# A change to a kernel

A Trainium2 kernel in raw Bass. Each change is traced through the code before it is run; then its result is given, and at the end why.

## The inputs

From the reference program:

~~~python
D_MODEL = 1024
BATCH = 1
SEQ = 256
DEPTH = 2
MLA_HEADS = 16
MLA_Q_RANK = 384
MLA_KV_RANK = 256
MLA_NOPE = 64
MLA_ROPE = 32
MLA_QK = MLA_NOPE + MLA_ROPE
MLA_V = 64
ROPE_THETA = 10000.0
Q_BLOCK = 128
GLA_HEADS = 4
GLA_DK = D_MODEL // 2 // GLA_HEADS
GLA_DV = D_MODEL // GLA_HEADS
GLA_GATE_RANK = 16
GLA_TAU = 16.0
GLA_CHUNK = 64
PEER_HEADS = 8
PEER_NKEYS = 128
PEER_EXPERTS = PEER_NKEYS * PEER_NKEYS
PEER_QDIM = 128
PEER_HALF = PEER_QDIM // 2
PEER_TOPK = 16
PEER_BLOCK = 128
NORM_EPS = 1e-6
N_MLA = (DEPTH + 1) // 2
N_GLA = DEPTH // 2
DEPTH_2 = 1
CHUNK = 64
D_CONV = 1024
CONV_WIDTH = 3
HEAD_DIM = 64
N_HEADS = 16
D_ATT = N_HEADS * HEAD_DIM
N_GROUPS = 4
EXPERTS_PER_GROUP = 8
N_EXPERTS = N_GROUPS * EXPERTS_PER_GROUP
TOP_K = 2
D_EXPERT = 512
MOE_BLOCK = 256
EPS = 1e-6
SPLITS = (D_CONV, D_CONV, D_CONV, D_ATT, D_ATT, D_ATT, N_HEADS, D_MODEL, D_MODEL)
D_IN_PROJ = sum(SPLITS)
_drawn_inputs = setup_inputs
def setup_inputs(seed=0):
    out = dict(first_inputs(seed))
    for name, value in second_inputs(seed + 1).items():
        if name != "x":
            out[name + "_2"] = value
    return out
def setup_inputs(seed=0):
    import zlib
    import numpy as np
    out = dict(_drawn_inputs(seed))
    spreads = {}
    factors = {'gla_b_g': 3.02, 'conv_b_2': 4.092, 'norm_final_g_2': 2.881}
    for name, (base, spread) in spreads.items():
        noise = np.random.default_rng([zlib.crc32(name.encode()), seed]).standard_normal(out[name].shape)
        drawn = base * np.exp(spread * noise) if base else spread * noise
        out[name] = __import__('jax').numpy.asarray(drawn.astype(out[name].dtype))
    for name, factor in factors.items():
        out[name] = (out[name] * factor).astype(out[name].dtype)
    return out
~~~

## The kernel

This version passes the check below. Parts that the changes do not touch are left out, as marked.

~~~python
import numpy as np
import concourse.bass as bass
from concourse import mybir
from contextlib import ExitStack
P = 128
S, D = 256, 1024
NT = S // P
KD = D // P
BANK = 512
EPS = 1e-6
NEG = -1e30
QR, KVR, ROPE, NOPE, DV = 384, 256, 32, 64, 64
H, QK = 16, NOPE + ROPE
HALF = ROPE // 2
GH, GDK, GDV, GR, CH = 4, 128, 256, 16, 64
# ... lines 16 to 20 left out
FH, FD = 16, 64
# ... lines 22 to 24 left out
GANG = P // SLOTS
QUADS = NE // GANG
PLACES = 8
NW, PIECE = 5, 2048
RU, RV = 9, 9
# ... lines 30 to 32 left out
NU = 4 * P
# ... lines 34 to 56 left out
def stage_jobs(stage, v):
# ... lines 58 to 67 left out
        return ["x0", "x1", "q0", "q1"] + [f"s{i}" for i in range(4)]
    if stage == "gla":
        return ["x0", "x1", "q", "k", "v0", "v1", "r0", "r1", "low", "gate", "kd", "at", "kv00", "kv01", "kv10",
                "kv11", "o0", "o1", "oT0", "oT1", "out0", "out1"]
    if stage == "mixa":
        return ["x00", "x01"]
# ... lines 74 to 80 stand in the diff
def attention_order(t):
    return [f"m{t}_{g}" for g in range(H // 2)]
def stage_steps(kind, stage, v):
    if kind == "dve":
        if stage == "mla":
            if v:
                return attention_order(1) + ["n1", "resid"]
            return (["xn", "cos_arg", "later_xn", "later_cos_arg", "lat", "qn", "kn", "later_lat"] + attention_order(0)
                    + ["n0", "later_qn", "resid"])
        if stage == "route":
            return (["xn", "later_kn", "shift0", "ready0"] if v == 0 else ["xn"]) + ["shift", "ready"]
        if stage == "gla":
            return ["xn", "abs", "b", "qd", "kd", "at", "state1", "on", "state2", "resid"]
# ... lines 94 to 100 stand in the diff
    if stage == "mla":
        return ([] if v else ["trig", "later_trig"]) + [f"e{v}_{g}" for g in range(H // 2)]
    if stage == "route":
        return ["exp0", "exp"] if v == 0 else ["exp"]
    if stage == "gla":
# ... lines 106 to 113 left out
    for key in STAGES:
# ... lines 115 to 122 left out
def banks():
    bank_of, before, used = {}, {}, [0] * NB
    for job, n in JOB.items():
        bank = min(range(stage_banks(*job[:2])), key=lambda b: used[b])
# ... lines 127 to 129 left out
BANK_OF, BANK_BEFORE = banks()
# ... lines 131 to 154 left out
def gather_order():
    order, n = [("u", n) for n in range(RU)] + [("v", n) for n in range(RV)], RV
    for m in range(RU, NU):
        order.append(("u", m))
        while n < NU and n + v_ahead(n) <= m:
            order.append(("v", n))
            n += 1
    return order + [("v", m) for m in range(n, NU)]
def row_targets():
    out, n = [0] * len(JOB), 0
    for g, beside in enumerate(BESIDE):
        n = g * P + LAG + 1 if g else 0
        for key in ([("route", 0)] if g == 0 else []) + beside:
            more = stage_rows(*key)
            for name in stage_jobs(*key):
                n += more.get(name, 0)
# ... lines 171 to 173 left out
SHARED = [NU - 1 - 2 * i for i in reversed(range(6))]
def summed(n):
    return n - sum(m < n for m in SHARED)
class Rows:
# ... lines 178 to 190 left out
    def close(self, g):
        self.until((g + 1) * P + LAG + (1 if g < 3 else 0))
def stage_pieces(stage, v):
# ... lines 194 to 208 left out
    if stage == "mix":
        out = []
        out += two("w_in_2", ["v01", "v11"], 5 * D)
        out.append(("w_in_2", 6 * D, FH, "f"))
        for m, c in (("cc", 1), ("cu", 2), ("cb", 0), ("q", 3), ("k", 4)):
            out += two("w_in_2", [f"{m}1", f"{m}3"], c * D)
        for m, c in (("gc", 6), ("ga", 7)):
            out += two("w_in_2", [f"{m}1", f"{m}3"], c * D + FH)
# ... lines 217 to 224 left out
PIECES = [(key, half) for key in STAGES for piece in stage_pieces(*key) for half in halves(*piece)]
def build(nc, a, out):
# ... lines 227 to 230 left out
    with ctx:
# ... lines 232 to 236 left out
        ident = sb("ident", [P, P])
        mask = sb("mask", [P, 2 * P])
        zeros, causal = mask[:, 0:P], mask[:, P:2 * P]
        ones = sb("ones", [P, P])
        before = sb("before", [P, P])
# ... lines 242 to 254 left out
        b_forget = sb("b_forget", [FH, 1])
        small = sb("small", [P, 256])
        rows = sb("rows", [P, (RU + RV) * D + NW * PIECE])
        ring = rows[:, (RU + RV) * D:].rearrange("p (s n) -> p s n", s=NW)
        u_rows = rows[:, 0:RU * D].rearrange("p (r d) -> p r d", r=RU)
        v_rows = rows[:, RU * D:(RU + RV) * D].rearrange("p (r d) -> p r d", r=RV)
        kept = sb("kept", [P, 6144])
        work = sb("work", [P, 8960])
# ... lines 263 to 270 left out
        def carve(region, at, *shape):
            n = int(np.prod(shape))
            v = region[:, at:at + n]
            if len(shape) == 2:
                v = v.rearrange("p (a b) -> p a b", a=shape[0])
            if len(shape) == 3:
                v = v.rearrange("p (a b c) -> p a b c", a=shape[0], b=shape[1])
            return v
# ... lines 279 to 291 left out
        l_xn, l_xT = carve(rows, 0, D), carve(rows, D, KD, P)
        l_q, l_lat, l_k = carve(rows, 0, H, QK), carve(rows, 2048, QR + KVR + ROPE), carve(rows, 2720, H, QK)
        l_cT = carve(rows, 4256, 5, P)
        p_down, p_out = carve(rows, 4256, KD, QR + KVR + ROPE), carve(rows, 9632, KD, D)
# ... lines 296 to 325 left out
        x_q, x_k = carve(work, 4112, KD, S), carve(work, 6160, KD, S)
        x_v = carve(rows, 8192, NT, D)
        x_oT = carve(rows, 10240, KD, S)
        x_cum, x_f = diag[:, 2:4, :].rearrange("p a b -> p (a b)"), carve(kept, 3072, S)
        x_cc, x_cb = carve(rows, 0, KD, S), carve(rows, 2048, KD, S)
# ... lines 331 to 337 stand in the diff
        x_out = [carve(work, 6144, D), carve(work, 4096, D)]
        hn = carve(work, 0, NT, D)
        e_xT = carve(work, 2048, KD, P)
        e_X = carve(work, 3072, 2, D)
        e_P = carve(work, 5120, NT, P)
# ... lines 343 to 377 left out
        filled = sem("filled")
        emptied = sem("emptied")
# ... lines 380 to 386 left out
        v_used = sem("v_used")
# ... lines 388 to 413 left out
        def heads_of(g):
            return [4 * (g // 2) + g % 2, 4 * (g // 2) + g % 2 + 2]
# ... lines 416 to 418 left out
        def piece_source(what, c0, n, k0, kn):
            if what[:-1].endswith("_gain"):
                return a[what.split("_")[0] + "_norm_g"][int(what[-1]):int(what[-1]) + 1, :].to_broadcast([P, D])
            if what == "mix_gain":
                return a["norm_mix_g_2"].to_broadcast([P, D])
# ... lines 424 to 426 left out
            if w is None:
# ... lines 428 to 436 left out
        def e_place(at):
            return (rows[:, 12288:16384], rows[:, 16384:20480], rows[:, 4096:8192], kept[:, 0:4096],
                    rows[:, 20480:24576], rows[:, 24576:28672], rows[:, 0:4096], rows[:, 8192:12288])[at % PLACES]
# ... lines 440 to 442 left out
        def e_here(eng, r, i, odd, m):
            for e in range(GANG):
                at = 3 * GANG * odd + GANG * m + e
                half = r * QUADS // 2 + i
                eng.wait_ge(e_w[at % PLACES], 16 * (3 * half + at // PLACES + 1))
        def load_matrix(eng, i, odd, m, e, cs=slice(0, None), here=None):
            w = (a["w_e_gate_2"], a["w_e_up_2"], a["w_e_down_2"])[m]
            src = w[bass.ds(GANG * (2 * i + odd) + e, 1), :, :].rearrange("e (p k) n -> p (e k) n", p=P)
            at = 3 * GANG * odd + GANG * m + e
            eng.dma_start(e_matrix(odd, m, e)[:, :, cs], src[:, :, cs]).then_inc(here or e_w[at % PLACES], 16)
        @block.sync
        def _(sp):
# ... lines 455 to 457 left out
            sp.dma_start(px[:, 1, :], a["attn_norm_g"][0:1, :].to_broadcast([P, D])).then_inc(first_gain_here, 16)
# ... lines 459 to 462 left out
            for n, (key, (what, c0, cols, last, k0, kn)) in enumerate(PIECES):
                if key == ("mix", 0) and PIECES[n - 1][0] != key:
                    sp.wait_ge(u_used, NU)
# ... lines 466 to 469 left out
                if n == NW - 1:
                    for i in range(2):
                        first_weight(p_out, a["mla_w_o"], i * KD // 2, (i + 1) * KD // 2).then_inc(out_here[i], 16)
                    sp.dma_start(e_rgain.unsqueeze(2), a["norm_ffn_g_2"].rearrange("o (k p) -> p k o", p=P), allow_slow_non_contiguous=True).then_inc(e_given, 16)
# ... lines 474 to 482 left out
            def load_four(r, i, odd):
                n = r * QUADS + 2 * i + odd
                last_four = isinstance(n, int) and n == QUADS - 1
                if isinstance(n, int) and n == 0:
                    for e in (3, 0, 1, 2):
                        first_free(GANG + e)
                        load_matrix(sp, i, odd, 1, e)
                    sp.dma_start(fin_gain, a["norm_final_g_2"].to_broadcast([P, D])).then_inc(fin_ready, 16)
                else:
                    sp.wait_ge(e_gu_filled, 2 * n)
                    for e in range(GANG):
                        load_matrix(sp, i, odd, 0, e)
                    sp.wait_ge(e_y_filled, 2 * n)
                    for e in range(GANG):
                        load_matrix(sp, i, odd, 1, e)
                sp.wait_ge(e_gu_filled, 2 * n + 1)
                if last_four:
                    for e in range(GANG):
                        load_matrix(sp, i, odd, 2, e, slice(0, BANK), e_half)
                for e in range(GANG):
                    load_matrix(sp, i, odd, 2, e, slice(BANK if last_four else 0, None))
# ... lines 504 to 521 left out
        def _(pool):
            pool.memset(ident[:], 0.0)
            pool.memset(causal, 0.0)
            pool.memset(ones[:], 1.0)
# ... lines 526 to 532 left out
            pool.affine_select(out=ident[:], in_=ident[:], compare_op=ALU.not_equal, fill=1.0, base=0,
                               pattern=[[-1, P]], channel_multiplier=1)
            pool.affine_select(out=causal, in_=causal, compare_op=ALU.is_ge, fill=-NEG, base=0,
# ... lines 536 to 538 left out
            second = rows[:, 0:CH]
            pool.affine_select(out=chunk_causal[:], in_=chunk_causal[:], compare_op=ALU.is_ge, fill=0.0, base=0,
                               pattern=[[1, CH]], channel_multiplier=-1)
            pool.affine_select(out=second, in_=ones[:, 0:CH], compare_op=ALU.is_ge, fill=0.0, base=CH,
# ... lines 543 to 560 left out
            def fetch_v(n):
# ... lines 562 to 564 left out
                elif n >= RV:
                    pool.wait_ge(v_used, summed(n - RV + 1))
# ... lines 567 to 577 left out
        def _(dve):
            links = [0]
            def link(ins):
                links[0] += 1
                ins.then_inc(dve_link, 1)
                dve.wait_ge(dve_link, links[0])
            def V(name, key):
                dve.sem_inc(dve_step, 1)
                done_names.append(key + (name,))
# ... lines 587 to 589 left out
            def got(key, name):
                last_got[0] = JOB[key + (name,)]
                rows_done.upto(last_got[0] - 1)
                dve.wait_ge(emptied, last_got[0])
# ... lines 594 to 602 left out
            def inverse_root(s, n):
                y, half = small[:, 80:80 + n], small[:, 100:100 + n]
                link(V_.tensor_scalar(half.bitcast(i32), s.bitcast(i32), 1, None, ALU.logical_shift_right))
                link(V_.tensor_scalar(y.bitcast(i32), half.bitcast(i32), -1.0, float(0x5f3759df), ALU.mult, ALU.add))
                for i in range(3):
                    link(V_.scalar_tensor_tensor(half, y, -0.5, y, ALU.mult, ALU.mult))
                    link(V_.tensor_tensor(half, half, s, ALU.mult))
                    link(V_.scalar_tensor_tensor(s if i == 2 else y, half, 1.5, y, ALU.add, ALU.mult))
            def norm(src, dst, gain):
                link(V_.tensor_tensor_reduce(out=dst, in0=src, in1=src, scale=1.0, scalar=0.0, op0=ALU.mult,
                                             op1=ALU.add, accum_out=small[:, 0:1]))
                rstd(0, 1, D)
                link(V_.scalar_tensor_tensor(dst, src, small[:, 0:1], gain, ALU.mult, ALU.mult))
            piece = [0]
            def gain_piece():
                n = next(i for i in range(piece[0], len(PIECES)) if "gain" in PIECES[i][1][0])
# ... lines 619 to 625 stand in the diff
                    low = small[:, 8 + 2 * (g % 2):10 + 2 * (g % 2)]
                    rows_done.upto(JOB[key + (f"S{t}_{g}",)] - 1)
                    if g >= 2:
# ... lines 629 to 636 stand in the diff
                    if g == divide_0_behind:
                        divide(key, 0, x_o[0])
            def divide(key, t, o):
                got(key, f"O{t}_7")
                den = small[:, 128 + H * t:128 + H * (t + 1)]
                o3 = o.rearrange("p (h d) -> p h d", h=H)
                link(V_.reciprocal(den, den))
                link(V_.tensor_tensor(o3, o3, den.unsqueeze(2).to_broadcast([P, H, DV]), ALU.mult))
# ... lines 645 to 664 left out
            def latents(lat, unread):
                for c, (o, n) in enumerate(((0, QR), (QR, KVR))):
                    last = V_.tensor_tensor_reduce(out=unread[:, o:o + n], in0=lat[:, o:o + n], in1=lat[:, o:o + n],
                                                   scale=1.0 / n, scalar=0.0, op0=ALU.mult, op1=ALU.add,
# ... lines 669 to 675 left out
            def key_rope(t, lat):
                rope, kr, kr_sum = lat[:, QR + KVR:], m_kr, small[:, 44:45]
                link(V_.tensor_tensor_reduce(out=kr, in0=rope, in1=rope, scale=1.0, scalar=0.0, op0=ALU.mult,
# ... lines 679 to 686 left out
                V_.tensor_tensor(kr[:, 0:HALF], m_krt[:, 0, :], m_krt[:, 1, :], ALU.subtract)
                link(V_.tensor_tensor(kr[:, HALF:], m_krt[:, 2, :], m_krt[:, 3, :], ALU.add))
            def query_norm(t, q):
# ... lines 690 to 693 left out
                link(V_.tensor_tensor(q, q, ss.unsqueeze(2).to_broadcast([P, H, QK]), ALU.mult))
                link(V_.tensor_tensor(q, q, qn_gain[:].unsqueeze(1).to_broadcast([P, H, QK]), ALU.mult))
                x1, x2 = q[:, :, NOPE:NOPE + HALF], q[:, :, NOPE + HALF:QK]
                sin, cos = (m_trig[t][:, j, :].unsqueeze(1).to_broadcast([P, H, HALF]) for j in (2, 3))
# ... lines 698 to 701 left out
                V_.tensor_tensor(x1, rope[:, 0], rope[:, 1], ALU.subtract)
                link(V_.tensor_tensor(x2, rope[:, 2], rope[:, 3], ALU.add))
            def key_norm(k, unread):
# ... lines 705 to 709 left out
                V_.tensor_tensor(k_nope, k_nope, ss.unsqueeze(2).to_broadcast([P, H, NOPE]), ALU.mult)
                link(V_.tensor_tensor(k[:, :, NOPE:QK], kr.unsqueeze(1).to_broadcast([P, H, ROPE]),
                                      ss.unsqueeze(2).to_broadcast([P, H, ROPE]), ALU.mult))
            def mla(t):
                key = ("mla", t)
                if t == 0:
# ... lines 716 to 743 left out
                    attend(key, 0, m_S, float(QK) ** -0.5)
# ... lines 745 to 750 left out
                else:
                    attend(key, 1, m_S, float(QK) ** -0.5)
# ... lines 753 to 775 left out
            def choose(key, first, end, ru, rp, gates, picks):
# ... lines 777 to 794 left out
                for dst, rows_of, n in ((wide, slice(0, WIDE), PK), (narrow, slice(WIDE, PK), NARROW)):
                    full = list(dst.shape)
                    last = V_.tensor_tensor(dst, val[:, :, 0, rows_of].unsqueeze(3).to_broadcast(full),
                                            val[:, :, 1, 0:n].unsqueeze(2).to_broadcast(full), ALU.add)
# ... lines 799 to 803 left out
                link(V_.tensor_tensor(gt, r_best[:, heads], r_best[:, heads, 0:1].to_broadcast([P, n_heads, PK]), ALU.subtract))
# ... lines 805 to 816 left out
                link(V_.tensor_tensor(sel[:, 1, :], digit[:, 2, :], digit[:, 3, :], ALU.subtract))
                idf = r_idf.rearrange("p (h c) k -> p h c k", c=2)[:, heads]
                ranks = ((slice(0, 8), 8), (slice(8, PK), PK))
                for c in range(2):
                    ab = sel[:, c, :].rearrange("p (h k) -> p h k", h=n_heads)
                    got_ab = ab_of[:, c, :].rearrange("p (h k) -> p h k", h=n_heads)
                    for ks, n in ranks:
                        full = [P, n_heads, 8, n]
                        last = V_.tensor_tensor(t4[:, :, ks, 0:n], ab[:, :, ks].unsqueeze(3).to_broadcast(full),
                                                iota16[:, 0:n].unsqueeze(1).unsqueeze(1).to_broadcast(full), ALU.is_equal)
                    link(last)
                    rows_after(FIRST_STEPS + 1 + 3 * c, 17 + 3 * c, 22)
                    for ks, n in ranks:
                        last = V_.tensor_tensor(t4[:, :, ks, 0:n], t4[:, :, ks, 0:n],
                                                idf[:, :, c, 0:n].unsqueeze(2).to_broadcast([P, n_heads, 8, n]), ALU.mult)
# ... lines 832 to 846 left out
                link(V_.tensor_tensor(gt, gt, den.unsqueeze(2).to_broadcast([P, n_heads, PK]), ALU.mult))
                V("ready0" if early else "ready", key)
            def row(n):
                if n >= P + LAG and (n - LAG) % P == 0:
                    add_experts((n - LAG) // P - 1)
                if n < NU:
# ... lines 853 to 861 left out
                    V_.tensor_tensor_reduce(out=u, in0=u, in1=tokens, scale=1.0, scalar=0.0, op0=ALU.mult,
                                            op1=ALU.add, accum_out=hid[:, r:r + 1]).then_inc(u_used, 1)
                n -= LAG - LEAD - BLK
                if n >= BLK and n % BLK == 0 and n <= NU:
# ... lines 866 to 869 left out
                    if n < NU:
                        return
                    dve.wait_ge(wgt_ready, NU // BLK)
# ... lines 873 to 878 left out
            def add_experts(g):
                t = g % 2
                dve.wait_ge(v_used, summed((g + 1) * P))
# ... lines 882 to 886 left out
            def gla(t):
# ... lines 888 to 894 left out
                V("abs", key)
                part(2, 8)
                dve.wait_ge(act_step, STEP["act"][key + ("ln",)])
                link(V_.scalar_tensor_tensor(g_z, g_z, 0.0, g_e, ALU.min, ALU.subtract))
                link(V_.tensor_scalar(g_z, g_z, 1.0 / TAU, None, ALU.mult))
                for hh in range(GH):
                    for c in range(2):
                        cs = slice(c * CH, (c + 1) * CH)
                        last = V_.tensor_tensor_scan(g_b[:, hh, cs], ones[:, 0:CH], g_z[:, hh, cs], 0.0, ALU.mult, ALU.add)
# ... lines 904 to 915 left out
                link(V_.scalar_tensor_tensor(g_at, g_at, 3e38, chunk_causal[:].unsqueeze(1).to_broadcast([P, GH, CH]),
# ... lines 917 to 920 left out
                for hh in range(GH):
                    last = V_.scalar_tensor_tensor(g_mid[:, hh, :], g_state[:, hh, :], g_eb[:, hh, CH - 1:CH], kv[0][:, hh, :],
# ... lines 923 to 935 left out
                link(V_.tensor_tensor(o3, o3, ss.unsqueeze(2).to_broadcast([P, GH, GDV]), ALU.mult))
                link(V_.tensor_tensor(o3, o3, on_gain[:].unsqueeze(1).to_broadcast([P, GH, GDV]), ALU.mult))
# ... lines 938 to 940 left out
                for hh in range(GH):
                    last = V_.scalar_tensor_tensor(g_state[:, hh, :], g_mid[:, hh, :], g_eb[:, hh, P - 1:P], kv[1][:, hh, :],
# ... lines 943 to 953 left out
            def mix(v):
                key = ("mix", 0)
                got(("mixa", 0), "x01")
                norm(h[:, 1, :], x_xn, mix_gain[0])
                V("xn1", key)
                got(key, "f")
                link(V_.scalar_tensor_tensor(x_nf_(), x_f[0:FH], -1.0, x_f[0:FH], ALU.mult, ALU.max))
# ... lines 961 to 969 stand in the diff
                link(V_.tensor_tensor(x_z[:, :, 2:], x_cc, x_cu, ALU.mult))
                for c in range(KD):
                    link(V_.tensor_scalar(x_cc[:, c, :], x_z[:, c, 0:S], conv_w[:, 0, c:c + 1], conv_b[:, c:c + 1], ALU.mult, ALU.add))
                    for i in (1, 2):
                        link(V_.scalar_tensor_tensor(x_cc[:, c, :], x_z[:, c, i:i + S], conv_w[:, i, c:c + 1], x_cc[:, c, :],
                                                     ALU.mult, ALU.add))
# ... lines 976 to 988 stand in the diff
                link(V_.tensor_tensor(x_yc, x_yc, x_gc, ALU.mult))
                for i in range(4):
                    got(key, f"ya{i}")
                    cs = slice(2 * i, 2 * i + 2)
                    link(V_.tensor_tensor(x_ya[:, cs, :], x_ya[:, cs, :], x_ga[:, cs, :], ALU.mult))
# ... lines 994 to 997 left out
                link(V_.tensor_tensor(e_router, e_router, e_rgain.unsqueeze(2).to_broadcast([P, KD, NG + NE]), ALU.mult))
# ... lines 999 to 1006 left out
            def inverse_rms(t):
                link(V_.tensor_tensor_reduce(out=hn[:, t, :], in0=h[:, t, :], in1=h[:, t, :], scale=1.0, scalar=0.0,
# ... lines 1009 to 1014 left out
            def x_nf_():
                return x_xn[0:FH, 0:S]
            def moe(v):
# ... lines 1018 to 1027 left out
                iota8 = iota16[:, 0:8].unsqueeze(1).to_broadcast([P, NT, 8])
                at = e_tmp[:, 0, 0:16].bitcast(u32).rearrange("p (t e) -> p t e", t=NT)
                atf = e_tmp[:, 0, 16:32].rearrange("p (t e) -> p t e", t=NT)
                def each(col):
                    return col.to_broadcast([P, NT, 8])
# ... lines 1033 to 1043 left out
                link(V_.tensor_tensor(e_le, le, oh.unsqueeze(3).to_broadcast([P, NT, NG, EPG]), ALU.mult))
# ... lines 1045 to 1050 left out
                def in_group(dst, x):
                    full = [P, NT, NG, EPG]
                    link(V_.tensor_tensor(dst.rearrange("p t (g e) -> p t g e", g=NG), x.unsqueeze(2).to_broadcast(full),
                                          oh.unsqueeze(3).to_broadcast(full), ALU.mult))
# ... lines 1055 to 1057 left out
                V_.tensor_tensor(g4, g4, e_gtop[:, :, 0:1].to_broadcast([P, NT, NG]), ALU.subtract)
                link(V_.tensor_tensor(e2[:, :, 1:2], e2[:, :, 1:2], e2[:, :, 0:1], ALU.subtract))
# ... lines 1060 to 1062 left out
                V("xn1", key)
# ... lines 1064 to 1066 left out
                def counts_and_weights():
# ... lines 1068 to 1076 left out
                    V_.tensor_tensor(a8, a8, each(sm.unsqueeze(2)), ALU.mult)
                    link(V_.tensor_tensor(den, sm, e2[:, :, 1:2].rearrange("p t o -> p (t o)"), ALU.mult))
                    link(V_.tensor_tensor(x8, x8, each(den.unsqueeze(2)), ALU.mult))
                    link(V_.tensor_tensor(w8, a8, x8, ALU.add))
                    in_group(e_W, w8)
                def four(r, i, odd):
# ... lines 1083 to 1089 left out
                    slot = e_iota[:, r * SLOTS:(r + 1) * SLOTS].unsqueeze(1).unsqueeze(1).to_broadcast(full)
                    pick = e_P.rearrange("p t (e s) -> p t e s", e=GANG)
                    made = V_.tensor_tensor(pick, slot, rk[:, :, cs].unsqueeze(3).to_broadcast(full), ALU.is_equal)
# ... lines 1093 to 1096 left out
                    V_.tensor_tensor(e_Pw.rearrange("p t (e s) -> p t e s", e=GANG), pick,
                                     e_W[:, :, cs].unsqueeze(3).to_broadcast(full), ALU.mult).then_inc(e_P_ready, 1)
# ... lines 1099 to 1121 left out
                link(V_.tensor_tensor_reduce(out=e_out[:, 1, :], in0=h[:, 1, :], in1=h[:, 1, :], scale=1.0, scalar=0.0, op0=ALU.mult,
# ... lines 1123 to 1133 left out
            for g, beside in enumerate(BESIDE):
                for stage, v in beside:
                    run[stage](v)
                rows_done.close(g)
# ... lines 1138 to 1142 left out
        def _(act):
            A_ = nc.scalar
            done_jobs, done_steps, links = [], [], [0]
            def empty(key, name, *moves):
                act.wait_ge(filled, JOB[key + (name,)])
                for dst, src, func, scale, bias in moves:
                    last = A_.activation(dst, src, func, scale=scale, bias=bias) if bias is not None else \
                        A_.activation(dst, src, func, scale=scale)
# ... lines 1151 to 1154 left out
            def table_for(func):
                A_.activation(small[:, 200:201], ones[:, 0:1], func)
            def copy(key, name, dst, cols=None, scale=1.0, func=ACT.Copy, parts=P):
                src = job_bank(key, name)
                if cols is not None:
                    src = src[:, 0:cols]
                src = src[0:parts]
                n = len(dst.shape)
                if n == 3:
                    src = src.rearrange("p (a b) -> p a b", a=dst.shape[1])
                empty(key, name, (dst, src, func, scale, None))
# ... lines 1166 to 1170 left out
            def link(ins):
                links[0] += 1
                ins.then_inc(act_link, 1)
                act.wait_ge(act_link, links[0])
            def attend(key, t, Sb, pT, o, other=lambda g: None):
                w = (t + 1) * P
                def exps(g):
                    seen(key, f"m{t}_{g}")
                    for e in range(2):
                        s = Sb[:, g % 2, e * w:(e + 1) * w]
                        den = 128 + H * t + heads_of(g)[e]
                        low = 8 + 2 * (g % 2) + e
                        last = A_.activation(s, s, ACT.Exp, scale=-1.0, bias=small[:, low:low + 1], accum_out=small[:, den:den + 1])
                        if e == 0:
                            last.then_inc(emptied, 1)
                            done_jobs.append(key + (f"S{t}_{g}",))
                    A(f"e{t}_{g}", key, last)
                    rows_done.upto(JOB[key + (f"S{t}_{g}",)])
                exps(0)
                exps(1)
                other(-1)
                for g in range(H // 2):
                    copy(key, f"T{t}_{g}", pT[:, g % 2, 0:2 * w], 2 * w)
                    if g + 2 < H // 2:
                        exps(g + 2)
                    other(g)
                    h0, h1 = heads_of(g)
                    copy(key, f"O{t}_{g}", o.rearrange("p (h d) -> p h d", h=H)[:, h0:h1 + 1:2, :], P)
# ... lines 1199 to 1201 left out
            def mla(t):
# ... lines 1203 to 1214 left out
                def later(g):
# ... lines 1216 to 1222 left out
                if t == 0:
# ... lines 1224 to 1247 left out
                    attend(key, 0, m_S, m_pT, m_o, later)
                    keys_values("later_kv", 3, l_k, 1)
                else:
                    attend(key, 1, m_S, m_pT, l_o)
# ... lines 1252 to 1292 left out
            def row(n):
                if n >= BLK and n % BLK == 0 and n <= NU:
# ... lines 1295 to 1299 left out
                if 0 <= n < NU:
# ... lines 1301 to 1304 left out
                    at = summed(n)
                    if at >= DIAGS:
                        act.wait_ge(v_used, at - DIAGS + 1)
                    A_.activation(diag[:, at % DIAGS, :], ident[:], ACT.Copy, scale=wgt[:, n % P:n % P + 1]).then_inc(diag_ready, 1)
            rows_done = Rows(row)
            def gla(t):
# ... lines 1311 to 1313 left out
                copy(key, "q", g_qT, scale=float(GDK) ** -0.5)
# ... lines 1315 to 1322 left out
                seen(key, "abs")
                last = A_.activation(g_e, g_e, ACT.Exp, scale=-1.0)
                A("exp", key, last)
                act.wait_ge(act_step, STEP["act"][key + ("exp",)])
                A("ln", key, A_.activation(g_e, g_e, ACT.Ln, bias=1.0))
# ... lines 1328 to 1330 left out
                A("eb", key, A_.activation(g_enb, g_b, ACT.Exp, scale=-1.0))
                rows_done.part(JOB[key + ("gate",)], 5, 8)
                for hh in range(GH):
                    for c in range(2):
                        cs = slice(c * CH, (c + 1) * CH)
                        last = A_.activation(g_kd[:, hh, cs], g_b[:, hh, cs], ACT.Exp, scale=-1.0,
                                             bias=g_b[:, hh, (c + 1) * CH - 1:(c + 1) * CH])
# ... lines 1338 to 1350 left out
            def mixa(v):
                for i in range(2):
                    copy(("mixa", 0), f"x0{i}", x_xT[:, 4 * i:4 * i + 4, 0:P])
            def mix(v):
                key = ("mix", 0)
# ... lines 1356 to 1361 stand in the diff
                    copy(key, f"x1{i}", x_xT[:, 4 * i:4 * i + 4, P:S])
                for i in range(2):
                    values(i, 1)
                empty(key, "f", (x_f[0:FH], job_bank(key, "f")[0:FH, 0:S], ACT.Identity, 1.0, b_forget[:, :]))
                def four(m, dst, **how):
# ... lines 1367 to 1369 left out
                seen(key, "abs")
                nf = x_xn[0:FH, 0:S]
                A("exp", key, A_.activation(nf, nf, ACT.Exp, scale=-1.0))
                act.wait_ge(act_step, STEP["act"][key + ("exp",)])
                A("ln", key, A_.activation(nf, nf, ACT.Ln, bias=1.0))
                four("cu", x_cu)
# ... lines 1376 to 1383 stand in the diff
                    copy(key, f"oT{t}_{i}", x_oT[:, 4 * i:4 * i + 4, t * P:(t + 1) * P])
                def conv_out(i):
                    seen(key, "convy")
                    quarter("yc", i, x_yc)
                def between(t, g):
# ... lines 1389 to 1391 left out
                    elif name in ("yc0", "yc1"):
                        conv_out(int(name[2]))
                    elif name:
                        quarter(name[:2], int(name[2]), x_gc if name[:2] == "gc" else x_ga)
                for t in range(NT):
# ... lines 1397 to 1403 stand in the diff
                conv_out(2)
                for i in range(2):
                    turned(1, i)
                conv_out(3)
                four("ya", x_ya)
                seen(key, "m3")
                for e in range(1, GANG):
                    load_matrix(act, 0, 0, 0, e)
# ... lines 1412 to 1467 left out
            for dst, src in ((lat_gain[:, 0:QR], a["mla_g_q_lat"].to_broadcast([P, QR])),
                             (lat_gain[:, QR:], a["mla_g_kv_lat"].to_broadcast([P, KVR])),
                             (qn_gain[:, :], a["mla_g_qn"].to_broadcast([P, QK])),
                             (kn_gain[:, :], a["mla_g_kn"].to_broadcast([P, QK])),
                             (on_gain[:, :], a["gla_g_on"].to_broadcast([P, GDV])),
# ... lines 1473 to 1484 left out
            for g, beside in enumerate(BESIDE):
                for stage, v in beside:
                    run[stage](v)
                rows_done.close(g)
# ... lines 1489 to 1493 left out
        def _(pe):
            mm, tp = nc.tensor.matmul, nc.tensor.transpose
            done_jobs, piece = [], [0]
            def idle(n):
                for _ in range(n):
                    mm(psum[:, 7, 0:2 * P], ones[:], mask[:], start=True, stop=True)
            def seen(key, name):
                pe.wait_ge(dve_step, STEP["dve"][key + (name,)])
            def got(key, name):
                pe.wait_ge(emptied, JOB[key + (name,)])
            def open_bank(key, name):
                n = JOB[key + (name,)]
                if BANK_BEFORE[n]:
                    pe.wait_ge(emptied, BANK_BEFORE[n])
                return job_bank(key, name)
            def close(key, name, last):
                last.then_inc(filled, 1)
                done_jobs.append(key + (name,))
                rows_done.upto(JOB[key + (name,)])
# ... lines 1513 to 1529 left out
            def transposes(key, name, sources):
                bank, at = open_bank(key, name), 0
                for s in sources:
                    parts, n = s.shape[1], s.shape[0]
                    last = tp(bank[0:parts, at:at + n], s, ident[0:n, 0:n])
                    at += n
                close(key, name, last)
            def chunks(x, i):
                return [x[:, c * P:(c + 1) * P] for c in range(4 * i, 4 * i + 4)]
            def project(key, name, lhs, rhs, kn, cols):
                bank = open_bank(key, name)
                for k in range(kn):
                    last = mm(bank[:, 0:cols], lhs(k), rhs(k), start=k == 0, stop=k == kn - 1)
                close(key, name, last)
            def project_T(key, name, w, cols, x, n):
                bank = open_bank(key, name)
                for i, c0 in enumerate(cols):
                    for k in range(KD):
                        last = mm(bank[:, i * n:(i + 1) * n], w.at(k)[:, c0:c0 + P], x[:, k, :], start=k == 0, stop=k == KD - 1)
                close(key, name, last)
            def attend(key, t, score, Sb, pT, vals, other=lambda g: None):
                w = (t + 1) * P
                def scores(g):
                    bank = open_bank(key, f"S{t}_{g}")
                    last = score(g, [bank[:, e * w:(e + 1) * w] for e in range(2)], w)
                    close(key, f"S{t}_{g}", last)
                scores(0)
                scores(1)
                other(-1)
                for g in range(H // 2):
                    pe.wait_ge(act_step, STEP["act"][key + (f"e{t}_{g}",)])
                    transposes(key, f"T{t}_{g}", [Sb[:, g % 2, c * P:(c + 1) * P] for c in range(2 * (t + 1))])
                    if g + 2 < H // 2:
                        scores(g + 2)
                    other(g)
                    got(key, f"T{t}_{g}")
                    bank = open_bank(key, f"O{t}_{g}")
                    for e in range(2):
                        for kt in range(t + 1):
                            c = e * (t + 1) + kt
                            last = mm(bank[:, e * DV:(e + 1) * DV], pT[:, g % 2, c * P:(c + 1) * P], vals(kt, heads_of(g)[e]),
                                      start=kt == 0, stop=kt == t)
                    close(key, f"O{t}_{g}", last)
# ... lines 1573 to 1576 left out
            def mla(t):
                key = ("mla", t)
                held = []
                def down(name, i, x):
                    c0, cols = ((0, BANK), (BANK, QR + KVR + ROPE - BANK))[i]
                    bank = open_bank(key, name)
                    for k in range(KD):
# ... lines 1584 to 1586 left out
                        last = mm(bank[:, 0:cols], x[:, k, :], p_down[:, k, c0:c0 + cols], start=k == 0, stop=k == KD - 1)
                    close(key, name, last)
# ... lines 1589 to 1597 left out
                def turned_heads(name, i, x):
                    transposes(key, f"{name}{i}", [x[:, hh, :] for hh in range(4 * i, 4 * i + 4)])
                def later(g):
# ... lines 1601 to 1611 left out
                def score(g, banks, w):
                    for e in range(2):
                        hh = heads_of(g)[e]
                        q = m_qT[0:QK, hh, :] if t == 0 else l_qT[hh // 8][0:QK, hh % 8, :]
                        last = mm(banks[e], q, k_T[0:QK, hh, 0:w], start=True, stop=True)
                    return last
                def values(kt, hh):
                    return k_V[:, kt, hh * DV:(hh + 1) * DV]
                if t == 0:
# ... lines 1621 to 1652 left out
                    attend(key, 0, score, m_S, m_pT, values, later)
                    keys_values("later_kv", 3, l_cT)
                else:
                    got(("route", 0), "later_kT3")
                    attend(key, 1, score, m_S, m_pT, values)
# ... lines 1658 to 1672 left out
            def route(v):
# ... lines 1674 to 1683 left out
                def scores(i):
                    bank = open_bank(key, f"s{i}")
                    for j in range(4):
                        hh, c = 4 * (i // 2) + j, i % 2
                        half = slice(c * 64, (c + 1) * 64)
                        last = mm(bank[:, j * P:(j + 1) * P], r_qT[half, hh, :], sub_keys[half, v // 2, :], start=True, stop=True)
                    close(key, f"s{i}", last)
                if v == 0:
# ... lines 1692 to 1697 left out
                    for i in range(4):
                        transposes(key, f"later_kT{i}", [l_k[:, hh, :] for hh in range(4 * i, 4 * i + 4)])
# ... lines 1700 to 1705 left out
            def row(n):
# ... lines 1707 to 1714 left out
                at = summed(n)
                pe.wait_ge(v_here[n % RV], 16 * (n // RV + 1))
                pe.wait_ge(diag_ready, at + 1)
                for c in range(2):
                    last = mm(psum[:, 6 + c, :], diag[:, at % DIAGS, :], v_rows[:, n % RV, c * BANK:(c + 1) * BANK],
                              start=r == 0, stop=summed(n + 1) == summed((g + 1) * P))
                last.then_inc(v_used, 1)
            rows_done = Rows(row)
            def gla(t):
# ... lines 1724 to 1733 left out
                w, bank = Weight(), open_bank(key, "low")
                for k in range(KD):
                    last = mm(bank[0:GR, 0:P], w.at(k), xT[:, k, :], start=k == 0, stop=k == KD - 1)
                close(key, "low", last)
                got(key, "low")
                bank = open_bank(key, "gate")
                for hh in range(GH):
                    last = mm(bank[:, hh * P:(hh + 1) * P], w_g2[:, hh * GDK:(hh + 1) * GDK], g_low[0:GR, :], start=True, stop=True)
                close(key, "gate", last)
                seen(key, "kd")
                transposes(key, "kd", [g_kd[:, hh, :] for hh in range(GH)])
                bank = open_bank(key, "at")
                for hh in range(GH):
                    for c in range(2):
                        cs = slice(c * CH, (c + 1) * CH)
                        last = mm(bank[cs, hh * CH:(hh + 1) * CH], g_enb[:, hh, cs], g_qT[:, hh, cs], start=True, stop=True)
                close(key, "at", last)
                got(key, "kd")
                for c in range(2):
                    cs = slice(c * CH, (c + 1) * CH)
                    for i in range(2):
                        bank = open_bank(key, f"kv{c}{i}")
                        for e in range(2):
                            hh = 2 * i + e
                            last = mm(bank[:, e * GDV:(e + 1) * GDV], g_kdn[cs, hh, :], g_v[cs, hh * GDV:(hh + 1) * GDV],
                                      start=True, stop=True)
                        close(key, f"kv{c}{i}", last)
                seen(key, "state1")
                for i in range(2):
                    bank = open_bank(key, f"o{i}")
                    for e in range(2):
                        hh = 2 * i + e
                        for c in range(2):
                            cs = slice(c * CH, (c + 1) * CH)
                            dst = bank[cs, e * GDV:(e + 1) * GDV]
                            mm(dst, g_at[cs, hh, :], g_v[cs, hh * GDV:(hh + 1) * GDV], start=True, stop=False)
                            last = mm(dst, g_qT[:, hh, cs], (g_state, g_mid)[c][:, hh, :], start=False, stop=True)
                    close(key, f"o{i}", last)
# ... lines 1772 to 1783 left out
            def mix(v):
# ... lines 1785 to 1798 left out
                def conv_out(i):
                    seen(key, "convy")
# ... lines 1801 to 1809 left out
                pe.wait_ge(u_used, NU)
                for i in range(2):
                    values(i, 0)
                seen(key, "xn1")
# ... lines 1814 to 1817 left out
                    values(i, 1)
                w, bank = Weight(), open_bank(key, "f")
                for k in range(KD):
                    last = mm(bank[0:FH, 0:S], w.at(k), x_xT[:, k, :], start=k == 0, stop=k == KD - 1)
                close(key, "f", last)
                for m in ("cc", "cu", "cb", "q", "k"):
# ... lines 1824 to 1840 stand in the diff
                conv_out(2)
                for i in range(2):
                    turned(1, i)
                conv_out(3)
                got(key, "oT1_1")
                for i in range(4):
                    quarter_T("ya", i, x_oT)
                ws = [Weight(), Weight()]
                def out(i, t):
                    bank = open_bank(key, f"o{i}{t}")
                    for k in range(KD):
                        if k % 2 == 0 and t == i == 0:
                            seen(key, f"m{k // 2}")
                        last = mm(bank, x_yc[:, k, t * P:(t + 1) * P], ws[i].at(k), start=k == 0, stop=k == KD - 1)
                    close(key, f"o{i}{t}", last)
# ... lines 1856 to 1867 left out
            def moe(v):
# ... lines 1869 to 1875 left out
                bank = open_bank(key, "rank")
                mm(bank[:, 0:NE], before[:], e_A[:, 0, :], start=True, stop=True)
                mm(bank[:, NE:2 * NE], ones[:], e_A[:, 0, :], start=True, stop=False)
                mm(bank[:, NE:2 * NE], before[:], e_A[:, 1, :], start=False, stop=True)
                mm(bank[:, 2 * NE:3 * NE], ones[:], e_A[:, 0, :], start=True, stop=False)
                close(key, "rank", mm(bank[:, 2 * NE:3 * NE], ones[:], e_A[:, 1, :], start=False, stop=True))
                got(key, "rank")
                def four(r, i, odd):
# ... lines 1884 to 1889 left out
                    for q in range(2):
                        for c in range(4):
                            for t in range(NT):
                                ch = 4 * q + c
                                last = mm(psum[:, 4 + q, c * P:(c + 1) * P], hn[:, t, ch * P:(ch + 1) * P], e_P[:, t, :],
                                          start=t == 0, stop=t == NT - 1)
                        last.then_inc(e_X_filled, 1)
                    for m in range(2):
                        e_here(pe, r, i, odd, m)
                        for k in range(KD):
                            if m == 0 and k % 4 == 0:
                                pe.wait_ge(e_X_read, 2 * n + k // 4 + 1)
                            for e in range(GANG):
                                cs = slice(e * SLOTS, (e + 1) * SLOTS)
                                last = mm(psum[cs, 6 + m, :], e_xT[:, k, cs], e_matrix(odd, m, e)[:, k, :],
# ... lines 1905 to 1907 left out
                    for t in range(NT):
                        last = tp(psum[:, 4, t * P:(t + 1) * P], e_Pw[:, t, :], ident[:])
                    last.then_inc(e_turned, 1)
                    pe.wait_ge(e_act_ready, n + 1)
                    for j in range(F // P):
                        last = tp(psum[:, 6, j * P:(j + 1) * P], e_act[:, j * P:(j + 1) * P], ident[:])
# ... lines 1914 to 1919 left out
                    for c in range(2):
                        if last_four and c == 1:
                            e_here(pe, r, i, odd, 2)
                        for j in range(F // P):
                            for e in range(GANG):
                                cs = slice(e * SLOTS, (e + 1) * SLOTS)
                                last = mm(psum[cs, 4 + c, :], e_actT[:, j, cs], e_matrix(odd, 2, e)[:, j, c * BANK:(c + 1) * BANK],
                                          start=j == 0, stop=j == F // P - 1)
                        last.then_inc(e_y_filled, 1)
                    for c in range(2):
                        pe.wait_ge(e_y_read, 2 * n + c + 1)
                        for t in range(NT):
                            last = mm(psum[:, 2 * t + c, :], e_PwT[:, t, :], e_y[:, c * BANK:(c + 1) * BANK],
# ... lines 1933 to 1950 left out
            for g, beside in enumerate(BESIDE):
                for stage, v in beside:
                    run[stage](v)
                rows_done.close(g)
# ... lines 1955 to 1994 left out
~~~

## The check

Each version is built for the chip and then run in the instruction-level simulator with its race detector on. The run must end, and the outputs must be finite and agree with the reference within bounds. A version can fail by a data race, a semaphore race, a deadlock, NaN or inf, wrong values, a read of memory that it has not written, or a refusal by the build. The simulator fills memory that was never written with NaN and refuses most reads of bytes that still belong to an earlier tile.

## Change 1, to the kernel above

~~~diff
--- before.py
+++ after.py
@@ -74,7 +74,6 @@
     if stage == "mix":
         return (["v00", "v10", "x10", "x11", "v01", "v11"]
                 + ["f"] + [f"{m}{i}" for m in ("cc", "cu", "cb", "q", "k") for i in range(4)]
-                + [f"fb{i}" for i in range(H // 2)]
                 + attention_jobs(0, BETWEEN[0]) + attention_jobs(1, BETWEEN[1])
                 + ["yc2"] + turned_jobs(1) + ["yc3"] + [f"ya{i}" for i in range(4)] + ["o00", "o10", "o01", "x00", "x01", "o11", "r0"])
     return ["x10", "x11", "r1", "rank"]
@@ -94,7 +93,7 @@
         if stage == "mixa":
             return ["xn0"]
         if stage == "mix":
-            return (["xn1", "abs", "cum", "convy", "bias"] + attention_order(0) + attention_order(1)[:4] + ["n0"]
+            return (["xn1", "abs", "cum", "convy"] + attention_order(0) + attention_order(1)[:4] + ["n0"]
                     + attention_order(1)[4:] + ["n1"] + [f"m{i}" for i in range(4)]
                     + ["router", "resid0", "rstd0", "xn0"])
         return ["resid1", "rstd1", "picked", "shift", "xn1", "keys", "sum0"]
@@ -331,7 +330,6 @@
         x_cu = carve(rows, 4096, KD, S)
         x_gc, x_ga = x_cu, carve(kept, 0, KD, S)
         x_S, x_pT = (px[:, i, :].rearrange("p (a b) -> p a b", a=2) for i in range(2))
-        x_bias = [carve(rows, 6144, H, P), carve(rows, 12288, H, S)]
         x_o = [carve(kept, 3328 + t * D, D) for t in range(NT)]
         x_xn = carve(kept, 2048, D)
         x_yc, x_ya = x_cc, x_xT
@@ -619,7 +617,7 @@
                 piece[0] = n + 1
                 dve.wait_ge(weights[n % NW], 16 * (n // NW + 1))
                 return piece_view(n)
-            def attend(key, t, Sb, scale, bias=None, divide_0_behind=None):
+            def attend(key, t, Sb, scale, divide_0_behind=None):
                 w = (t + 1) * P
                 for g in range(H // 2):
                     s = Sb[:, g % 2, 0:2 * w].rearrange("p (a w) -> p a w", a=2)
@@ -629,8 +627,7 @@
                         dve.wait_ge(filled, JOB[key + (f"T{t}_{g - 2}",)])
                     dve.wait_ge(filled, JOB[key + (f"S{t}_{g}",)])
                     bank = job_bank(key, f"S{t}_{g}")[:, 0:2 * w].rearrange("p (a w) -> p a w", a=2)
-                    h0, h1 = heads_of(g)
-                    more = mask[:, 2 * P - w:].unsqueeze(1).to_broadcast([P, 2, w]) if bias is None else bias[:, h0:h1 + 1:2, :]
+                    more = mask[:, 2 * P - w:].unsqueeze(1).to_broadcast([P, 2, w])
                     link(V_.scalar_tensor_tensor(s, bank, -scale, more, ALU.mult, ALU.add))
                     link(V_.tensor_reduce(low, s, X, ALU.min))
                     V(f"m{t}_{g}", key)
@@ -961,9 +958,9 @@
                 V("abs", key)
                 act_got(key, "ln", "f")
                 link(V_.scalar_tensor_tensor(x_f[0:FH], x_f[0:FH], 0.0, x_nf_(), ALU.min, ALU.subtract))
-                link(V_.tensor_tensor_scan(x_cum[0:FH, 0:P], ones[0:FH, :], x_f[0:FH, 0:P], 0.0, ALU.mult, ALU.add))
+                link(V_.tensor_tensor_scan(x_cum[0:FH, 0:P], ones[0:FH, :], x_f[0:FH, 0:P], 0.0, ALU.mult, ALU.subtract))
                 link(V_.tensor_tensor_scan(x_cum[0:FH, P:S], ones[0:FH, :], x_f[0:FH, P:S], x_cum[0:FH, P - 1:P],
-                                           ALU.mult, ALU.add))
+                                           ALU.mult, ALU.subtract))
                 V("cum", key)
                 V_.memset(x_z[:, :, 0:2], 0.0)
                 got(key, "cu3")
@@ -976,13 +973,8 @@
                 got(key, "cb3")
                 link(V_.tensor_tensor(x_cb, x_cb, x_cc, ALU.mult))
                 V("convy", key)
-                got(key, f"fb{H // 2 - 1}")
-                later = causal.unsqueeze(1).to_broadcast([P, H, P])
-                V_.tensor_tensor(x_bias[0], x_bias[1][:, :, 0:P], later, ALU.add)
-                link(V_.tensor_tensor(x_bias[1][:, :, P:S], x_bias[1][:, :, P:S], later, ALU.add))
-                V("bias", key)
-                attend(key, 0, x_S, 1.0, x_bias[0])
-                attend(key, 1, x_S, 1.0, x_bias[1], divide_0_behind=3)
+                attend(key, 0, x_S, 1.0)
+                attend(key, 1, x_S, 1.0, divide_0_behind=3)
                 divide(key, 1, x_o[1])
                 got(key, "yc3")
                 dve.wait_ge(act_step, STEP["act"][key + ("sig",)])
@@ -1356,6 +1348,8 @@
                 def values(i, t):
                     copy(key, f"v{i}{t}", x_v[:, t, i * BANK:(i + 1) * BANK])
                 act.wait_ge(v_taken, len(SHARED))
+                act.wait_ge(v_used, summed(NU))
+                load_matrix(act, 0, 0, 0, 0)
                 for i in range(2):
                     values(i, 0)
                 for i in range(2):
@@ -1376,8 +1370,6 @@
                 four("cb", x_cb)
                 four("q", x_q, scale=FD ** -0.5)
                 four("k", x_k)
-                for i in range(H // 2):
-                    copy(key, f"fb{i}", x_bias[1][:, 2 * i:2 * i + 2, :])
                 def quarter(m, i, dst):
                     copy(key, f"{m}{i}", dst[:, 2 * i:2 * i + 2, :])
                 def turned(t, i):
@@ -1397,7 +1389,6 @@
                     attend(key, t, x_S, x_pT, x_o[t], lambda g: between(t, g))
                 act.dma_start(e_router, a["w_router"].rearrange("(k p) n -> p k n", p=P)).then_inc(e_given, 16)
                 act.dma_start(e_gain, a["norm_ffn_g_2"].to_broadcast([P, D])).then_inc(e_given, 16)
-                load_matrix(act, 0, 0, 0, 0)
                 act.wait_ge(emptied, JOB[key + ("ga3",)])
                 A_.activation(x_gc, x_gc, ACT.Sigmoid)
                 A("sig", key, A_.activation(x_ga, x_ga, ACT.Sigmoid))
@@ -1824,17 +1815,13 @@
                     for i in range(4):
                         quarter_T(m, i, x_xT)
                 seen(key, "cum")
-                for i in range(H // 2):
-                    bank = open_bank(key, f"fb{i}")
-                    for e in range(2):
-                        pick = ident[0:FH, 2 * i + e:2 * i + e + 1].to_broadcast([FH, P])
-                        last = mm(bank[:, e * S:(e + 1) * S], pick, x_cum[0:FH, :], start=True, stop=True)
-                    close(key, f"fb{i}", last)
                 for t in range(NT):
                     def score(g, banks, w):
                         for e, hh in enumerate(heads_of(g)):
                             half = slice(hh % 2 * FD, (hh % 2 + 1) * FD)
-                            last = mm(banks[e], x_q[half, hh // 2, t * P:(t + 1) * P], x_k[half, hh // 2, 0:w], start=True, stop=True)
+                            mm(banks[e], x_q[half, hh // 2, t * P:(t + 1) * P], x_k[half, hh // 2, 0:w], start=True, stop=False)
+                            pick = ident[0:FH, hh:hh + 1].to_broadcast([FH, P])
+                            last = mm(banks[e], pick, x_cum[0:FH, 0:w], start=False, stop=True)
                         return last
                     attend(key, t, score, x_S, x_pT, lambda kt, hh: x_v[:, kt, hh * FD:(hh + 1) * FD],
                            lambda g: between(t, g))
~~~

### Trace

1. The hunks in order.
   - Job list: the eight `fb{i}` jobs leave the mix stage.
   - DVE steps: `"bias"` leaves.
   - `x_bias` (rows 6144:8192 and 12288:16384) leaves.
   - DVE `attend` always adds `mask`.
   - Both scans into `x_cum` subtract.
   - DVE drops the `fb7` wait and both bias adds.
   - ACT gains `act.wait_ge(v_used, summed(NU))` and issues `load_matrix(act, 0, 0, 0, 0)` early. The `fb` copies and the late load go.
   - PE drops the `fb` matmuls, and each `score` gains a `pick` matmul on `x_cum`.

2. Sign of the result. Before, `s = -bank + cum_k`, with the causal fill added. Now `x_cum` holds `1*state - f`, which is -cum, and the second half starts from `x_cum[0:FH, P - 1:P]`, already negated. The bank becomes q·k - cum_k, so `-scale*bank + more` with scale 1.0 gives -q·k + cum_k + mask. The values agree.

3. Mask widths. For t=0, w=128 and `mask[:, 128:256]` is `causal`. For t=1, w=256 and the slice is `zeros` followed by `causal`. The fill is `-NEG`, +1e30 on the negated score, and `ACT.Exp` with scale=-1.0 sends it to zero. This is the mask that the MLA attention already uses.

4. PSUM accumulation. For e=0 the q·k matmul has start=True and `pick` has start=False. Only then does e=1 start. Does e=1's start destroy e=0? The Trainium skill's PSUM page says that a first matmul clears bits over the bank and not data, and e=0 is complete by then. Column halves of w=128 or 256 fit 512 fp32. That closes.

5. Row tiles. For odd g both heads are odd, so q and k sit on partitions 64:128 with K=64, while `pick` has K=16 on partitions 0:16. Can these two writes meet in one bank? The same page measures a collision between different row tiles of one tiling mode; 64-row and 16-row operands are not shown to be one mode. This stays a risk that the Trainium skill does not decide.

6. Operands of `pick`. `ident[0:FH, hh:hh+1]` broadcast to [16, 128] and `x_cum[0:FH, 0:w]` have the same partitions and contraction as in the removed `fb` matmul. `x_cum` lives in `diag[:, 2:4, :]` and is now read throughout both attentions. ACT writes `diag` in `row`, which ends at NU, before `cum`. No printed mix line writes it again.

7. Early expert load. `at` = 0, so `e_place(0)` is rows[:, 12288:16384], which is v slots 3 to 6 (9216 + 3*1024 = 12288). Could a v row still be unread? `summed(NU)` = 512 - 6 = 506, the number of PE increments of `v_used`, and `v_taken` >= 6 covers the six shared rows, of which 501, 507 and 509 fall in slots 6, 3 and 5. `x_v` (8192:10240) and `x_oT` (10240:12288) stop below 12288. The removed `x_bias[1]` was the mix user of that range. The load still adds one 16 to `e_w[0]`, and the next user of place 0 is at=8, behind `e_gu_filled`. This load is ordered.

8. Waits that left with the `fb` block. On PE, each `open_bank(key, f"fb{i}")` waited for an older job's `emptied`. With the eight `fb` jobs between `k3` and `S0_0`, and banks chosen as the least recently used (`min(..., key=lambda b: used[b])`), the predecessor of `S0_0`'s bank was an `fb` job for up to eight banks in rotation. ACT copies `k` by `four("k", x_k)` before any `fb`, so waiting for an `fb` job's `emptied` also proved that `x_q` and `x_k` were written.

9. What does PE now wait for between `k3` and the first score? The contiguous printed lines are `quarter_T(m, i, x_xT)`, `seen(key, "cum")`, then `attend`, whose first act is `scores(0)`: `open_bank(key, "S0_0")` and then a matmul reading `x_q` and `x_k`. No `got(key, "k3")` stands there.

10. Does `cum` cover the copies? DVE's `cum` follows `act_got(key, "ln", "f")`. ACT issues `ln` before `four("cu", x_cu)`, and `q` and `k` come two further fours later. So `cum` can be reached with no `k` copy done.

11. Does the bank wait cover them? Counting back from `S0_0`: k3, k2, k1, k0 are 1 to 4 jobs back, q3 is 5, q2 is 6, q1 is 7 and q0 is 8. The count from `stage_banks` is left out. PSUM has eight banks, of which experts hold 6 and 7, so a rotation of six gives q2 and one of eight gives q0. For g=0, `heads_of(0)` = [0, 2], so the matmul reads chunks 0 and 1 of `x_k`, which job `k0` writes (presumably the same quarter split as `quarter`: 2i:2i+2). `emptied` >= q2 does not imply k0 emptied. Only a rotation of four or fewer would close `S0_0`. `S0_1`, which opens next and also reads `k0`, waits for q3 in a six-bank rotation.

12. Could anything else order it? `Weight` waits concern SP's ring, and k1, k2 and k3 open banks whose predecessors are older still. PE running three more projections after `k0` makes the copy likely to be early in time, but no semaphore says so. From g=2 on, T0_0 waits for `e0_0`, which ACT issues after all `k` copies, so later scores are ordered. The exposed reads are those of `scores(0)` and `scores(1)`.

13. DVE's lost `got(key, "fb7")` matters less: `attend` itself waits `filled` for `S0_g` before writing `x_S`.

14. Weighing. Arithmetic, accumulation and the early load hold. The missing PE wait on the ACT writes of `x_k` comes first, as an unordered read after write on `x_k` at `S0_0`; the race detector should report it unless the hidden bank count is four or fewer. The row-tile question ranks second. The forecast is a data race.

Verdict before the run: it fails with a data race (chance of passing: 24 in 100).

### Result

The version failed with a data race.

~~~text
RaceCondition: Single-core race (core 0)
READ(work) without proper synchronization with prior op WRITE(work) which is Activation instruction #848, but this READ is only synchronized with Activation instructions through #847.
Prior Instruction I-11302 : ACT Activation wait:S[filled]>=200 out=[dt.float32@work_set+6160:[[8960, 128], [1, 512]]] in=[dt.float32@psum_set+512:[[4096, 128], [1, 512]], 0, 1, 0] func=ActivationFunctionType.Copy  update:S[emptied]++1
Current Instruction I-15869 :  PE Matmult wait:S[emptied]>=198 out=[dt.float32@psum_set+1536:[[4096, 128], [1, 128]]] in=[dt.float32@work_set+6160:[[8960, 64], [1, 128]], dt.float32@work_set+4112:[[8960, 64], [1, 128]]] start_tensor_calc=True stop_tensor_calc=False tile_size=(64, 128) tile_position=(0, 0) 
~~~

## Trying a fix

Steps 9 to 11 found it. Activation #848, waiting `filled` >= 200, is the `k0` copy into `x_k` (work 6160). The PE Matmult of `S0_0`, job 204, waited only `emptied` >= 198, job `q2`: the rotation of six banks. PE needs `k3`, job 203, emptied.

~~~diff
--- before.py
+++ after.py
@@ -1816,4 +1816,5 @@
                         quarter_T(m, i, x_xT)
                 seen(key, "cum")
+                got(key, "k3")
                 for t in range(NT):
                     def score(g, banks, w):
~~~

ACT empties jobs in order, so `emptied` at `k3` covers every `q` and `k` copy before `scores(0)` and `scores(1)`. No deadlock is expected: PE has closed `k3` already, and those copies need no score. The remaining risks are the row-tile question of step 5, with `pick` on rows 0:16 beside odd heads on 64:128, and the early expert load against left-out lines. A pass is more likely. Chance of passing: 80 in 100.

The patched version passed the check.

The run confirms that the wait on `k3` closes the reported race and that the rest passes the simulator's check; it was not run on a chip. The patch cures the fault and keeps the whole change. "PE needs `k3`" overstates it: `scores(0)` and `scores(1)` read only chunks 0 and 1 of `x_k`, so `k0` would do. What it gives up is overlap of those scores with the copies of `k1` to `k3`.

## Why change 1 failed

The Trainium skill's overview page gives the rule: engines run in parallel and are ordered by semaphores alone, so a read of memory that another engine writes needs a wait covering that write. Before the change, the score's bank wait, likely on an `fb` job that ACT empties after the `k` copies, supplied it by accident. Without it, a chip could read stale keys.

The trace in hindsight. The forecast of a data race was right. Steps 9 to 11 decided it: no `got(key, "k3")`, `cum` reachable early, and "a rotation of six gives q2". Step 11 left the bank count open, because `stage_banks` is left out; the message settled it.

Step 10 errs in "`q` and `k` come two further fours later": after `cu`, `cb` is one later, `q` two and `k` three. Its conclusion stands.

The row-tile doubt of step 5 remains: the patched version keeps the same `pick` matmuls, and its simulator pass settles nothing about a chip. The PSUM page that step 5 rests on also quotes a rule that names no mode: different row tiles cannot access one PSUM bank at the same time, and software has to keep them apart.

To carry over. When a removal drops jobs between a producer's copies and a consumer, list the bank waits those jobs supplied, count how many jobs back the consumer's new bank wait reaches, and check that it, or another wait before the read, reaches the last copy that writes the bytes read.
